# A change to a kernel

A Trainium2 kernel in Tile. Each change is traced through the code before it is run; then its result is given, and at the end why.

## The inputs

From the reference program:

~~~python
D_MODEL = 1024
BATCH = 1
SEQ = 512
DEPTH = 1
GRID_W = 64
CTX_LEN = 256
N_MIXERS = 2
N_A_LAYERS = (DEPTH + N_MIXERS - 1) // N_MIXERS
N_B_LAYERS = DEPTH // N_MIXERS
POOL_WINDOWS = (2, 4, 8, 16)
POOL_GROUPS = 4
POOL_GROUP_DIM = D_MODEL // POOL_GROUPS
NA_HEADS = 16
NA_HEAD_DIM = D_MODEL // NA_HEADS
WIN_H = 8
WIN_W = 16
COL_BAND = 2 * WIN_W
D_FF = 2816
CONV_W = 3
ADA_CHUNKS = 6
EPS = 1e-6
NEG_INF = -1e30
DEPTH_2 = 2
CHUNK = 64
Q_BLOCK = 128
N_HEADS = 16
HEAD_DIM = 64
D_ATT = N_HEADS * HEAD_DIM
SSM_GROUP = 16
D_SSM = D_MODEL
N_GROUPS = D_SSM // SSM_GROUP
STATE = 64
_FF_RAW = -(-8 * D_MODEL // 3)
D_FF_2 = -(-_FF_RAW // 256) * 256
N_FOX = (DEPTH_2 + 1) // 2
N_S5 = DEPTH_2 // 2
DT_MIN = 1e-3
DT_MAX = 1e-1
_drawn_inputs = setup_inputs
def setup_inputs(seed=0):
    out = dict(first_inputs(seed))
    for name, value in second_inputs(seed + 1).items():
        if name != "x":
            out[name + "_2"] = value
    return out
def setup_inputs(seed=0):
    import zlib
    import numpy as np
    out = dict(_drawn_inputs(seed))
    spreads = {}
    factors = {'ffn_conv_b': 3.846,
     'fox_q_gain_2': 4.061,
     'fox_k_gain_2': 4.102,
     's5_lam_re_2': 200.0,
     'mix_post_gain_2': 2.757,
     'ffn_post_gain_2': 3.717,
     's5_log_dt_2': 37.28,
     's5_lam_im_2': 34.456,
     's5_b_re_2': 48.048,
     's5_b_im_2': 48.224,
     's5_c_re_2': 48.864,
     's5_c_im_2': 48.12}
    for name, (base, spread) in spreads.items():
        noise = np.random.default_rng([zlib.crc32(name.encode()), seed]).standard_normal(out[name].shape)
        drawn = base * np.exp(spread * noise) if base else spread * noise
        out[name] = jnp.asarray(drawn.astype(out[name].dtype))
    for name, factor in factors.items():
        out[name] = (out[name] * factor).astype(out[name].dtype)
    return out
~~~

## The kernel

This version passes the check below. Parts that the changes do not touch are left out, as marked.

~~~python
from contextlib import ExitStack
import numpy as np
import concourse.bass as bass
import concourse.tile as tile
from concourse import mybir
from concourse._compat import with_exitstack
F32 = mybir.dt.float32
F32R = mybir.dt.float32r
I32 = mybir.dt.int32
AF = mybir.ActivationFunctionType
ALU = mybir.AluOpType
PSUM = bass.MemoryType.PSUM
S = 512
D = 1024
KD = 8
FF = 2816
EPS = 1e-6
PARTS = (5, 6, 5, 6)
NW = 8
# ... lines 20 to 25 stand in the diff
                  ("ffn_post", 8), ("pool_scale", 8), ("conv_w", 132), ("conv_b", 44),
                  ("pre2", 16), ("post2", 16), ("fpre2", 16), ("fpost2", 16),
# ... lines 28 to 31 left out
class Weights:
    def __init__(self, k, units):
# ... lines 34 to 36 left out
        self.limit = len(units)
    def dma(self):
        while self.nd < min(len(self.units), self.limit) and self.nd - self.np < RAW:
# ... lines 40 to 43 left out
            self.raw.append(t)
            self.nd += 1
    def prep(self, eng=None):
        nc = self.k.nc
        eng = eng or nc.vector
        self.dma()
        t = self.raw.pop(0)
        n = t.shape[1]
        hi = self.k.wp.tile([128, 1024], F32R, name="whi", tag="whi", bufs=NW)[:, :n]
        lo = self.k.wp.tile([128, 1024], F32R, name="wlo", tag="wlo", bufs=NW)[:, :n]
        nc.scalar.activation(hi, t, AF.Copy)
        eng.tensor_tensor(lo, t, hi.bitcast(F32), op=ALU.subtract)
        self.ready.append((hi, lo))
        self.np += 1
        self.dma()
    def fill(self):
        while self.np < min(len(self.units), self.limit, self.freed + NW):
            self.prep()
    def get(self):
        assert self.ready, "weights not ready"
        self.ng += 1
        return self.ready.pop(0)
    def retire(self, n):
        self.freed += n
        assert self.freed <= self.ng
        self.fill()
class Kern:
    def __init__(self, ctx, tc, a):
        self.tc, self.nc, self.a, self.ctx = tc, tc.nc, a, ctx
        nc = self.nc
        self.cp = ctx.enter_context(tc.tile_pool(name="cp", bufs=1))
        self.wp = ctx.enter_context(tc.tile_pool(name="wp", bufs=1))
        self.xp = ctx.enter_context(tc.tile_pool(name="xp", bufs=1))
        self.pp = ctx.enter_context(tc.tile_pool(name="pp", bufs=8, space=PSUM))
        self.sp = None
        self.dram = ctx.enter_context(tc.tile_pool(name="dr", bufs=1, space=bass.MemoryType.DRAM))
        self.bg = []
    def ps(self, name="ps"):
        return self.pp.tile([128, 512], F32, name=name, tag="ps", bufs=8)
    def s(self, name="s", dt=F32):
        return self.sp.tile([128, 512], dt, name=name, tag="s")
    def small(self, shape, name, dt=F32, bufs=2):
        return self.cp.tile(shape, dt, name=name, tag=name, bufs=bufs)
    def col(self, name, i):
        if name == "g2p":
            return self.g2p[:, i:i + 1]
        o, w = _COLS[name]
        assert i < w
        return self.cols[:, o + i:o + i + 1]
# ... lines 93 to 100 left out
    def split(self, src, hi, lo):
        self.nc.scalar.activation(hi, src, AF.Copy)
        self.nc.vector.tensor_tensor(lo, src, hi.bitcast(F32), op=ALU.subtract)
    def consts(self):
        nc = self.nc
        self.cols = self.cp.tile([128, NCOLS], F32, name="cols")
        nc.sync.dma_start(self.cols, self.a["cols"])
        self.ident = self.cp.tile([128, 128], F32, name="ident")
        nc.sync.dma_start(self.ident, self.a["ident"])
        self.ones = self.cp.tile([128, 2], F32, name="ones")
# ... lines 111 to 116 stand in the diff
            t = self.xp.tile([128, S], F32, name=f"x{k}")
            self.nc.sync.dma_start(t, self.a["x"][:, k, :])
            self.x.append(t)
    def sums(self, ps, ssq, tts):
        for t in tts:
# ... lines 122 to 150 stand in the diff
                                  self.ident, start=True, stop=True)
    def boundary(self, fin, post, pre, nxt):
        nc = self.nc
        x = self.x
# ... lines 155 to 171 stand in the diff
                f()
            evac(m, None, p)
            fin.retire(m)
        last = list(range(KD - sk, KD))
        for m in last:
            p = self.ps()
            for f in fin.thunks(m, 0, p):
# ... lines 179 to 279 stand in the diff
        self.bcast(p, rs, (0, 1, 2, 3))
        t = self.s("rsbc")
        self.nc.scalar.activation(t, p, AF.Copy)
        return t
class FFN:
    def __init__(self, k, conv):
        self.k, self.conv = k, conv
        self.rs = None
        self.y = None
    def begin(self):
        k = self.k
        self.gu = [k.w.get() for _ in range(4)]
        self.gp = [k.ps("grp") for _ in range(4)]
    def group(self, kk, h):
        c = slice(0, S) if h is None else (slice(0, HALF), slice(HALF, S))[h]
        uh, ul = self.u
        for (wh, wl), p in zip(self.gu, self.gp):
            w = slice(kk * 128, (kk + 1) * 128)
            self.k.mm3(p[:, c], wh[:, w], wl[:, w], uh[kk][:, c], ul[kk][:, c], kk == 0, kk == KD - 1)
    def up(self, wu, p):
        uh, ul = self.u
# ... lines 301 to 303 left out
    def evac(self, m, pg, pv, quick):
        k, nc = self.k, self.k.nc
        h = k.s("h")
        if self.conv:
            acc = []
            for j, p in ((0, pg), (22, pv)):
                t = k.s("cv")
                nc.scalar.activation(t, p, AF.Identity, bias=k.col("conv_b", j + m),
                                     scale=k.col("conv_w", 44 + j + m))
                nc.vector.scalar_tensor_tensor(t[:, 1:S], p[:, 0:S - 1], k.col("conv_w", j + m), t[:, 1:S],
                                               op0=ALU.mult, op1=ALU.add)
                nc.vector.scalar_tensor_tensor(t[:, 0:S - 1], p[:, 1:S], k.col("conv_w", 88 + j + m),
                                               t[:, 0:S - 1], op0=ALU.mult, op1=ALU.add)
                acc.append(t)
            g = k.s("gl")
            nc.scalar.activation(g, acc[0], AF.Gelu_apprx_tanh)
            v = acc[1]
        else:
            t = k.s("tg")
            nc.vector.tensor_tensor(t, pg, self.rsb, op=ALU.mult)
            g = k.s("sg")
            nc.scalar.activation(g, t, AF.Silu)
            v = k.s("tv")
            nc.vector.tensor_tensor(v, pv, self.rsb, op=ALU.mult)
        (nc.vector if quick else nc.gpsimd).tensor_tensor(h, g, v, op=ALU.mult)
        hh, hl = k.s("hh", F32R), k.s("hl", F32R)
        k.split(h, hh, hl)
        self.h.append((hh, hl))
# ... lines 332 to 371 left out
            p0, p1 = k.ps("py"), k.ps("py")
# ... lines 373 to 381 left out
                p = k.ps("py")
# ... lines 383 to 388 left out
    def thunks(self, m, h, p):
# ... lines 390 to 394 left out
        pc = slice(0, S) if h is None else slice(0, HALF)
        return [self.dthunk(self.fw[m], p[:, pc], j, c, n) for j in range(n)]
    def retire(self, m):
        if m < KD - self.skew:
            self.k.w.retire(1)
        elif m == KD - 1:
            self.k.w.retire(self.skew)
    def fin(self):
        return Fin(self)
class Fin:
# ... lines 405 to 410 left out
    def retire(self, m):
        self.f.retire(m)
    def evac(self, y, c, ps, pc):
        self.f.k.nc.vector.tensor_tensor(y[:, c], y[:, c], ps[:, pc], op=ALU.add)
class Start:
    def __init__(self, k):
        self.k = k
    def issue(self, n):
        k = self.k
        for j, i, kind in self.queue[:n]:
            if j == "w":
                k.w.limit = i
                k.w.dma()
                continue
            if j == "pool":
                t = k.wp.tile([128, 1024], F32, name="poolw", tag="raw", bufs=RAW)
# ... lines 427 to 433 stand in the diff
            t = k.wp.tile([128, 1024], F32, name="ada" + kind, tag=tag, bufs=nb)
            k.nc.sync.dma_start(t, src)
            self.pc[j, i, kind] = [t[:, 0:512], t[:, 512:1024]]
        self.queue = self.queue[n:]
    def dots(self, t, col):
        for i in range(2):
            self.k.nc.vector.tensor_tensor_reduce(out=t[i], in0=t[i], in1=self.csb[i], op0=ALU.mult, op1=ALU.add,
# ... lines 441 to 446 stand in the diff
            self.k.nc.gpsimd.tensor_tensor(t[h], t[h], self.csb[h], op=ALU.mult)
    def pool_sum(self, j, i):
        t = self.pc.pop((j, i, "d"))
        c = j * 8 + 4 + i
        for h in range(2):
            self.k.nc.scalar.activation(t[h], t[h], AF.Copy, accum_out=self.dc[:, h, c:c + 1])
    def pe(self, j, i):
        k, nc = self.k, self.k.nc
        if i in (0, 4):
            self.row[j, i // 4] = k.ps("ar")
        t = self.pc.pop((j, i, "p"))
        p = self.row[j, i // 4]
        w = 512 if i < 4 else 256
        n = 1024 // w
        for h in range(n):
            kk = n * (i % 4) + h
            nc.tensor.matmul(p[0:1, 0:w], self.cs[:, kk:kk + 1], t[h * w // 512][:, h * w % 512:h * w % 512 + w],
                             start=kk == 0, stop=kk == 7)
    def prow(self, j, q=0):
        k = self.k
        self.arow[j, q] = k.s("arow")
        w = 256 if q else 512
        k.nc.scalar.activation(self.arow[j, q][0:1, 0:w], self.row.pop((j, q))[0:1, 0:w], AF.Copy)
    def pcols(self, j, q=0):
        k, nc = self.k, self.k.nc
        p = k.ps("ac")
        r = self.arow.pop((j, q))
        n = 2 if q else 4
        for i in range(n):
            nc.tensor.matmul(p[:, i:i + 1], r[0:1, i * 128:(i + 1) * 128], k.ones[0:1, 0:1], start=True, stop=True)
        c = slice(j * 8 + 4 * q, j * 8 + 4 * q + n)
        nc.vector.tensor_tensor(self.mods[:, c], p[:, 0:n], k.cslice("ada_b")[:, c], op=ALU.add)
    def warm(self, n):
        k = self.k
# ... lines 481 to 489 stand in the diff
        return self.mods[:, j * 8:(j + 1) * 8]
    def sums(self, q):
        k, nc = self.k, self.k.nc
        if self.sp is None:
            self.sp, self.ns = k.ps("sums"), 0
        for t in range(4):
            nc.tensor.matmul(self.sp[:, t:t + 1], q[:, t * 128:(t + 1) * 128], k.ones[:, 0:1],
                             start=self.ns == 0, stop=False, skip_group_check=True)
            self.ns += 1
# ... lines 499 to 506 stand in the diff
        p = self.k.ps("bc")
        self.k.bcast(p, r, range(4))
        return p
    def square(self, i, src, plan):
        k, nc = self.k, self.k.nc
        q = k.s("sq")
        nc.scalar.activation(q, src, AF.Square)
        n = plan[i]
        if n == len(self.sq):
            self.sq.append(q)
        else:
            (nc.vector if n else nc.gpsimd).tensor_tensor(self.sq[n], self.sq[n], q, op=ALU.add)
        if n not in plan[i + 1:]:
            self.late_sums.append(self.sq[n])
    def flush(self):
        for q in self.late_sums:
            self.sums(q)
        self.late_sums = []
    def window(self, i, eng):
        k, nc = self.k, self.k.nc
        g = i // 2
        w = 2 << g
# ... lines 529 to 537 stand in the diff
            tt(out[:, 1:512], u[:, 0:511], u[:, 1:512], op=ALU.add)
            tt(out[:, 0:1], u[:, 0:1], ec[:, 0:1], op=ALU.mult)
        else:
            bufs = list(self.scr[eng])
            a = bufs.pop(0)
            lo, hi = 1, 527
            eng.tensor_copy(a[:, 8:9], u[:, 0:1])
            eng.tensor_copy(a[:, 520:521], u[:, 511:512])
            tt(a[:, 9:520], u[:, 0:511], u[:, 1:512], op=ALU.add)
            d = 1
            while 4 * d < w:
                lo, hi = lo + d, hi - d
                b = bufs.pop(0)
                tt(b[:, lo:hi], a[:, lo - d:hi - d], a[:, lo + d:hi + d], op=ALU.add)
                a = b
                d *= 2
# ... lines 554 to 564 stand in the diff
        for h in range(2):
            hi, src = self.pw[i][0][h], t[:, h * 512:(h + 1) * 512]
            self.k.nc.scalar.activation(hi, src, AF.Copy)
            self.k.nc.gpsimd.tensor_tensor(self.pw[i][1][h], src, hi.bitcast(F32), op=ALU.subtract)
    def run(self, nxt):
# ... lines 570 to 572 left out
        self.pc, self.row, self.arow, self.win = {}, {}, {}, {}
        self.mods = k.cp.tile([128, 48], F32, name="mods")
        self.dc = k.cp.tile([128, 2, 48], F32, name="dc")
        self.cs = k.cp.tile([128, 8], F32, name="cs")
        self.edge = k.cp.tile([128, 64], F32, name="edge")
        self.csb = [k.s("csb") for _ in range(2)]
        nc.sync.dma_start(self.edge, k.a["edge"])
# ... lines 580 to 586 stand in the diff
        self.scr = {}
        for eng in (nc.vector, nc.gpsimd):
            self.scr[eng] = [k.wp.tile([128, 1024], F32, name="win", tag="whi", bufs=NW)[:, 0:528] for _ in range(3)]
            nc.gpsimd.memset(self.scr[eng][0][:, 0:8], 0.0)
            nc.gpsimd.memset(self.scr[eng][0][:, 521:528], 0.0)
        mw = k.small([128, 8], "mw", bufs=1)
# ... lines 593 to 598 left out
        for h in range(2):
            cb.append(k.ps("cb"))
            nc.tensor.matmul(cb[h], k.row1, k.crow[h][0:1, :], start=True, stop=True)
        self.warm(14)
        self.sq = []
# ... lines 604 to 610 left out
        def pe(j, i):
            self.pe(j, i)
            self.issue(2)
        r = self.root()
        pe(1, 0)
        bc = self.bcast(r)
        bcs = k.s("bcs")
        nc.scalar.activation(bcs, bc, AF.Copy)
        pe(1, 1)
        xr = self.xr = [k.s("xr") for i in range(KD)]
# ... lines 621 to 626 stand in the diff
        self.dve(1, 2)
        for i in (0, 1):
            self.window(i, nc.vector)
        self.dve(1, 3)
        self.pe(1, 4)
        pe(1, 3)
# ... lines 633 to 642 stand in the diff
        self.window(5, nc.vector)
        self.dve(0, 2)
# ... lines 645 to 649 left out
        gm = k.small([128, 8], "gm", bufs=1)
        nsh = k.small([128, 8], "nsh", bufs=1)
        nc.vector.scalar_tensor_tensor(gm, self.mod(1), 1.0, mw, op0=ALU.add, op1=ALU.mult)
        self.prow(0)
# ... lines 654 to 660 stand in the diff
        pe(2, 0)
        pe(2, 1)
        self.warm(2)
        self.pool_split(0)
        self.pool_split(1)
        y = [None] * KD
        z = [None] * KD
        self.sq = []
        def pool_mm(g):
            wh, wl = self.pw[g // 2]
            r = []
            for mt in range(2):
                p = k.ps("pp")
                for kt in range(2):
                    o = slice(kt * 256 + mt * 128, kt * 256 + mt * 128 + 128)
# ... lines 676 to 698 left out
        for i in range(KD + 1):
            if i < KD:
# ... lines 701 to 712 left out
        yev(r)
        self.prow(2)
# ... lines 715 to 726 stand in the diff
        bc = self.bcast(r)
# ... lines 728 to 774 stand in the diff
        nxt.u = (uh, ul)
        self.warm(4)
        for i in range(KD):
            b = sh2[:, i:i + 1]
            nc.scalar.activation(uh[i], xr[i], AF.Identity, bias=b)
            if i + 1 < KD:
                u1(i + 1)
            nc.vector.scalar_tensor_tensor(ul[i], xr[i], b, uh[i].bitcast(F32), op0=ALU.add, op1=ALU.subtract)
            nxt.group(i, None)
            if i == 3:
                k.w.limit = len(k.w.units)
                k.w.fill()
        k.bg += [lambda kk=kk: self.late(kk) for kk in range(9)]
        k.g2p = k.cp.tile([128, 8], F32, name="g2p")
    def late(self, n):
        k, nc = self.k, self.k.nc
        if n:
            self.dots(self.pc.pop(n - 1), 40 + n - 1)
        if n < 8:
            self.pc[n] = [k.s("ada5") for _ in range(2)]
# ... lines 795 to 801 stand in the diff
        self.k, self.z, self.perm = k, z, perm
        self.skew, self.y = 4, None
        self.w, self.p, self.done = {}, {}, {}
# ... lines 805 to 808 left out
    def mv(self, t, h):
        if not self.perm:
            return t if h is None else t[:, h * HALF:(h + 1) * HALF]
        if h is None:
            return t
        return t.rearrange("p (t j) -> p t j", t=8)[:, :, h * 32:(h + 1) * 32]
    def thunks(self, m, h, p, n=KD):
# ... lines 816 to 828 left out
    def retire(self, m):
        if m < KD - self.skew:
            self.k.w.retire(1)
        elif m == KD - 1:
            self.k.w.retire(self.skew)
    def evac(self, y, c, ps, pc):
        if self.perm:
            nj = (pc.stop - pc.start) // 8
            o = y[:, c].rearrange("p (j t) -> p j t", t=8)
            i = ps[:, pc].rearrange("p (t j) -> p j t", j=nj)
            self.k.nc.scalar.activation(o, i, AF.Copy)
        else:
            self.k.nc.scalar.activation(y[:, c], ps[:, pc], AF.Copy)
class Fox:
    def __init__(self, k):
        self.k = k
        self.rs = None
# ... lines 846 to 848 left out
        self.gp = [k.ps("grp") for _ in range(4)]
    def group(self, kk, h):
        uh, ul = self.u
        mm = self.k.nc.tensor.matmul
        for t in ((0, 1), (2, 3))[h] if h is not None else range(4):
            tc = slice(t * 128, (t + 1) * 128)
            for c in range(2):
                wh, wl = self.gu[2 * c + kk // 4]
                ws = slice((kk % 4) * 256, (kk % 4 + 1) * 256)
                out = self.gp[t][:, c * 256:(c + 1) * 256]
                first, last = kk == 0, kk == KD - 1
                mm(out, uh[kk][:, tc], wh[:, ws], start=first and c == 0, stop=False, skip_group_check=True)
                mm(out, uh[kk][:, tc], wl[:, ws], start=False, stop=False, skip_group_check=True)
                mm(out, ul[kk][:, tc], wh[:, ws], start=False, stop=last, skip_group_check=True)
# ... lines 863 to 868 left out
    def tok(self, us, t, out, n=256):
        uh, ul = self.u
# ... lines 871 to 881 left out
                p = k.ps("pc")
# ... lines 883 to 895 left out
    def qk_ev(self, pr):
        k, nc = self.k, self.k.nc
        def ev(t, p):
            if t == 0:
                self.qr[pr] = [k.s("qr") for _ in range(2)]
            o = self.qr[pr][t // 2][:, (t % 2) * 256:(t % 2 + 1) * 256]
            nc.scalar.activation(o, p, AF.Copy, scale=self.rs[:, t:t + 1])
# ... lines 903 to 905 left out
    def qk_norm(self, pr):
        k, nc = self.k, self.k.nc
        ss = k.small([128, 16], "qss", bufs=2)
        r = k.small([128, 16], "qrn", bufs=2)
        qr = self.qr[pr]
        for i in range(2):
            q = k.s("qsq")
# ... lines 913 to 920 stand in the diff
    def qk_tr(self, pr):
        k, nc = self.k, self.k.nc
        qr = self.qr.pop(pr)
        out = []
        for j in range(2):
# ... lines 926 to 930 left out
            g = (self.qg8 if j == 0 else k.col("kg", 0))
            nc.scalar.activation(hi, p, AF.Copy, scale=g)
            nc.vector.scalar_tensor_tensor(lo, p, g, hi.bitcast(F32), op0=ALU.mult, op1=ALU.subtract)
# ... lines 934 to 956 left out
        nc.scalar.activation(e, e, AF.Exp, scale=-1.0)
# ... lines 958 to 963 left out
        nc.scalar.activation(e, c, AF.Copy, scale=-1.0)
# ... lines 965 to 971 left out
    SEG = ((0, 0, 128), (0, 128, 384), (1, 0, 384), (2, 0, 512))
# ... lines 973 to 987 left out
    def sc(self, h):
# ... lines 989 to 997 left out
        nm = k.small([128, 4], "nm", bufs=2)
# ... lines 999 to 1022 left out
    def tr(self, h):
        k, nc = self.k, self.k.nc
        s3 = self.p.pop(h)
        ps = [k.ps("ptr") for _ in range(3)]
        pt = [k.s("pT") for _ in range(3)]
        for j in range(4):
            i, o = ((0, 0), (1, 0), (2, 0), (1, 384))[j]
            for b in range(j, 4):
                si, c0, _ = self.SEG[b]
# ... lines 1032 to 1097 left out
        nc.vector.tensor_scalar(self.hrs, self.rs, 0.5, None, op0=ALU.mult)
# ... lines 1099 to 1117 left out
        for kind, i in (("q", 3), ("v", 1), ("q", 4), ("q", 5), ("g", 0), ("v", 2), ("q", 6), ("v", 3),
                        ("q", 7), ("g", 1), ("g", 2), ("g", 3)):
# ... lines 1120 to 1160 left out
class S5Prep:
# ... lines 1162 to 1170 left out
        self.st, self.bc = {}, {}
# ... lines 1172 to 1186 left out
    def init0(self):
# ... lines 1188 to 1202 left out
        dt, lr, th = w[:, 0:32], w[:, 32:64], w[:, 64:96]
# ... lines 1204 to 1225 left out
        nc.scalar.activation(sn, sn, AF.Sin, scale=-1.0, bias=self.hpi)
        nc.vector.tensor_tensor(self.pr, self.pr, sn, op=ALU.mult)
        self.rv = []
# ... lines 1229 to 1233 left out
    def init2(self):
        k, nc = self.k, self.k.nc
        tt = nc.vector.tensor_tensor
# ... lines 1237 to 1241 left out
        tt(t[1], lre, lre, op=ALU.mult)
        tt(t[2], lim, lim, op=ALU.mult)
        tt(t[1], t[1], t[2], op=ALU.add)
        nc.vector.reciprocal(t[1], t[1])
        tt(t[2], nre, lre, op=ALU.mult)
        tt(t[3], aim, lim, op=ALU.mult)
        tt(t[2], t[2], t[3], op=ALU.add)
        tt(self.zr, t[2], t[1], op=ALU.mult)
        tt(t[2], aim, lre, op=ALU.mult)
        tt(t[3], nre, lim, op=ALU.mult)
        tt(t[2], t[2], t[3], op=ALU.subtract)
        tt(self.zi, t[2], t[1], op=ALU.mult)
    def elem(self, i):
# ... lines 1255 to 1262 left out
        bc = self.bc.pop(i)
# ... lines 1264 to 1301 left out
    def mats(self, i):
# ... lines 1303 to 1308 left out
        for h in range(2):
            hr = slice(64 * h, 64 * h + 64)
            for ri, c in ((0, cr), (1, ci)):
                src = c[hr].rearrange("p (r x) -> p r x", r=2)[:, :, 16:144]
# ... lines 1313 to 1337 left out
class S5:
    def __init__(self, k, prep):
        self.k, self.prep = k, prep
# ... lines 1341 to 1343 left out
        self.gp = [k.ps("grp") for _ in range(4)]
    group = FFN.group
# ... lines 1346 to 1378 left out
    def sv(self, m):
# ... lines 1380 to 1393 left out
        tt, gt = nc.vector.tensor_tensor, nc.gpsimd.tensor_tensor
        ar, ai, br, bi = a[:, 0:256], a[:, 256:512], b[:, 0:256], b[:, 256:512]
        tt(ar, vr, c, op=ALU.mult)
        tt(br, vi, s, op=ALU.mult)
        tt(ai, vi, c, op=ALU.mult)
        tt(bi, vr, s, op=ALU.mult)
        tt(ar, ar, br, op=ALU.add)
        tt(ai, ai, bi, op=ALU.subtract)
# ... lines 1402 to 1411 left out
        tt(w1, bi, s, op=ALU.mult)
        tt(w2, bi, c, op=ALU.mult)
# ... lines 1414 to 1458 left out
        nc.scalar.activation(t, p, AF.Tanh, scale=0.5)
        nc.vector.scalar_tensor_tensor(t, t, 1.0, y, op0=ALU.add, op1=ALU.mult)
        hi, lo = k.s("zh", F32R), k.s("zl", F32R)
        nc.scalar.activation(hi, t, AF.Copy, scale=0.5)
# ... lines 1463 to 1465 left out
    def run(self):
# ... lines 1467 to 1480 left out
        gw, gp = [], []
# ... lines 1482 to 1534 left out
        for _ in range(n):
# ... lines 1536 to 1540 left out
def prestart(k, nxt, pre):
    nc = k.nc
    nxt.begin()
    uh = [k.s("uh", F32R) for _ in range(KD)]
    ul = [k.s("ul", F32R) for _ in range(KD)]
    nxt.u = (uh, ul)
    ssq = k.s("ssq2")
    for i in range(KD):
        g = k.col(*pre(i))
        nc.scalar.activation(uh[i], k.x[i], AF.Copy, scale=g)
        nc.vector.scalar_tensor_tensor(ul[i], k.x[i], g, uh[i].bitcast(F32), op0=ALU.mult, op1=ALU.subtract)
        if i == 0:
            nc.scalar.activation(ssq, k.x[i], AF.Square)
        else:
            q = k.s("sq")
            nc.scalar.activation(q, k.x[i], AF.Square)
            nc.gpsimd.tensor_tensor(ssq, ssq, q, op=ALU.add)
        nxt.group(i, None)
# ... lines 1559 to 1566 stand in the diff
    units = []
    for ph in phases:
        if ph == "p1":
            units += ffn_units(a["f1_up"], [a["f1_d%d" % p] for p in range(len(PARTS))])
        if ph == "m0":
            units += list_units(a["fox_qk"], 8, 2)[:4] + [a["fox_v0"][:, :816], a["fox_v0"][:, 816:1632],
                                                           a["fox_v0"][:, 1632:]]
            for kind, i in (("q", 2), ("q", 3), ("v", 1), ("q", 4), ("q", 5), ("g", 0), ("v", 2), ("q", 6),
                            ("v", 3), ("q", 7), ("g", 1), ("g", 2), ("g", 3)):
                t = {"q": a["fox_qk"], "v": a["fox_v"], "g": a["fox_g"]}[kind]
                i = i - 1 if kind == "v" else i
# ... lines 1578 to 1586 left out
    with tc.manual_schedule():
        k.consts()
        k.sp = ctx.enter_context(tc.tile_pool(name="sp", bufs=NSLOT))
# ... lines 1590 to 1626 left out
        o.post = lambda j: ("g2p", j)
    if ph[0] == "m":
        o = Fox(k) if i == 0 else S5(k, k.prep)
        o.pre, o.post = (lambda j: ("pre2", i * 8 + j)), (lambda j: ("post2", i * 8 + j))
    if ph[0] == "w":
        o = FFN(k, False)
        o.pre, o.post = (lambda j: ("fpre2", i * 8 + j)), (lambda j: ("fpost2", i * 8 + j))
# ... lines 1634 to 1653 left out
def down_units(w):
    out = []
    h0 = 0
    for n in PARTS:
        b = np.asarray(w)[h0 * 128:(h0 + n) * 128].reshape(n, 128, 8, 128).transpose(2, 1, 0, 3)
        out.append(np.ascontiguousarray(b.reshape(8, 128, n * 128)))
        h0 += n
    return out
def ssm_order():
    return np.arange(128).reshape(8, 16).T.ravel()
def tok_units(w):
    w = np.asarray(w)
    return w.reshape(8, 128, w.shape[1]).transpose(1, 0, 2).reshape(128, -1)
def sq_units(w):
    return np.ascontiguousarray(np.asarray(w).reshape(8, 128, 8, 128).transpose(2, 1, 0, 3).reshape(8, 128, 1024))
def host_arrays(ins):
    f = {}
    w = np.asarray(ins["ada_w"])[0].reshape(1024, 6, 1024)[:, :5]
# ... lines 1672 to 1679 stand in the diff
                                     .transpose(0, 3, 1, 2, 4).reshape(2, 128, 1024))
    t = np.arange(S)
    e = np.zeros((4, 16), np.float32)
    for g, w in enumerate((2, 4, 8, 16)):
        r = w / (np.minimum(t + w // 2, S) - np.maximum(t - w // 2, 0)).astype(np.float32)
        e[g, :8], e[g, 8:] = r[:8], r[-8:]
    f["edge"] = np.ascontiguousarray(np.broadcast_to(e.reshape(1, 64), (128, 64)))
    w = np.asarray(ins["ffn_w_up"])[0]
    f["f1_up"] = up_units(w[:, :FF], w[:, FF:])
    for p, d in enumerate(down_units(np.asarray(ins["ffn_w_down"])[0])):
# ... lines 1690 to 1741 left out
~~~

## The check

Each version is built for the chip and then run in the instruction-level simulator with its race detector on. The run must end, and the outputs must be finite and agree with the reference within bounds. A version can fail by a data race, a semaphore race, a deadlock, NaN or inf, wrong values, a read of memory that it has not written, or a refusal by the build. The simulator fills memory that was never written with NaN and refuses most reads of bytes that still belong to an earlier tile. Tile gives a tile its slot at its first write; tiles of one tag take their slots in the order in which the code first writes them, while other ready work may be reordered; a deadlock over slots is found when the kernel is built.

## Change 1, to the kernel above

~~~diff
--- before.py
+++ after.py
@@ -20,6 +20,7 @@
 RAW = 3
 NSLOT = 51
 HALF = 256
+I_SUM, I_BC = 4, 9
 _COLS = {}
 _n = 0
 for _name, _w in (("c", 8), ("ada_b", 48), ("mix_pre", 8), ("mix_post", 8), ("ffn_pre", 8),
@@ -111,6 +112,8 @@
         nc.gpsimd.memset(self.ones, 1.0)
         self.row1 = self.cp.tile([1, 128], F32, name="row1")
         nc.gpsimd.memset(self.row1, 1.0)
+        self.mhalf = self.cp.tile([128, 16], F32, name="mhalf")
+        nc.gpsimd.memset(self.mhalf, -0.5)
     def load_x(self):
         self.x = []
         for k in range(KD):
@@ -122,29 +125,9 @@
             self.nc.tensor.matmul(ps[:, t:t + 1], ssq[:, t * 128:(t + 1) * 128], self.ones[:, 0:1],
                                   start=True, stop=True)
     def rsqrt(self, src, n, out, mean, eps):
-        nc = self.nc
-        nm = f"nr{n}"
-        v = self.small([128, n], nm + "v")
-        w = self.small([128, n], nm + "w")
-        i = self.small([128, n], nm + "i", I32)
-        ts, tt, stt = nc.vector.tensor_scalar, nc.vector.tensor_tensor, nc.vector.scalar_tensor_tensor
-        th = [
-            lambda: ts(v, src, mean, eps, op0=ALU.mult, op1=ALU.add),
-            lambda: ts(w, src, 0.5 * mean, 0.5 * eps, op0=ALU.mult, op1=ALU.add),
-            lambda: ts(i, v.bitcast(I32), 1, None, op0=ALU.logical_shift_right),
-            lambda: ts(i, i, -1, 0x5F3759DF - 2 ** 31, op0=ALU.mult, op1=ALU.add),
-        ]
-        cur = i.bitcast(F32)
-        for it in range(3):
-            t = self.small([128, n], nm + f"t{it}")
-            y = out if it == 2 else self.small([128, n], nm + f"y{it}")
-            th += [
-                lambda t=t, cur=cur: tt(t, cur, cur, op=ALU.mult),
-                lambda t=t: tt(t, t, w, op=ALU.mult),
-                lambda t=t, y=y, cur=cur: stt(y, t, 1.5, cur, op0=ALU.subtract, op1=ALU.mult),
-            ]
-            cur = y
-        return th
+        v = self.small([128, n], f"rv{n}")
+        self.nc.vector.tensor_scalar(v, src, mean, eps, op0=ALU.mult, op1=ALU.add)
+        self.nc.gpsimd.tensor_tensor(out, v, self.mhalf[:, 0:n], op=ALU.pow)
     def bcast(self, ps, r, tts):
         for t in tts:
             self.nc.tensor.matmul(ps[:, t * 128:(t + 1) * 128], r[:, t:t + 1].to_broadcast([128, 128]),
@@ -155,17 +138,18 @@
         sk = fin.skew
         y = [self.s(f"y{m}") if fin.y is None else fin.y[m] for m in range(KD)]
         ssq = self.s("ssq")
+        q7 = self.s("q7")
         H = (slice(0, HALF), slice(HALF, S))
         def evac(m, h, ps):
             c = slice(0, S) if h is None else H[h]
             pc = slice(0, S) if h is None else slice(0, HALF)
             fin.evac(y[m], c, ps, pc)
-            if m == 0:
-                nc.scalar.activation(ssq[:, c], y[m][:, c], AF.Square)
+            if m in (0, KD - 1):
+                nc.scalar.activation((q7 if m else ssq)[:, c], y[m][:, c], AF.Square)
                 return
             q = self.s("sq")
             nc.scalar.activation(q[:, c], y[m][:, c], AF.Square)
-            (nc.gpsimd if h is None else nc.vector).tensor_tensor(ssq[:, c], ssq[:, c], q[:, c], op=ALU.add)
+            nc.gpsimd.tensor_tensor(ssq[:, c], ssq[:, c], q[:, c], op=ALU.add)
         for m in range(KD - sk):
             p = fin.psum(m)
             for f in fin.thunks(m, None, p):
@@ -179,101 +163,107 @@
                 f()
             evac(m, 0, p)
         sps = self.ps("sums")
-        bps = self.ps("bc")
+        bps = [self.ps("bc"), None]
         r1 = self.small([128, 4], "r1")
+        def stats(h):
+            for i, q in enumerate((ssq, q7)):
+                for t in (2 * h, 2 * h + 1):
+                    nc.tensor.matmul(sps[:, t:t + 1], q[:, t * 128:(t + 1) * 128], self.ones[:, 0:1],
+                                     start=i == 0 and t == 2 * h, stop=i == 1, skip_group_check=True)
+        def root(h):
+            c = slice(2 * h, 2 * h + 2)
+            self.rsqrt(sps[:, c], 2, r1[:, c], 1.0 / D, EPS)
+        xt = {}
+        if nxt is not None:
+            uh = [self.s("uh", F32R) for _ in range(KD)]
+            ul = [self.s("ul", F32R) for _ in range(KD)]
+            nxt.u = (uh, ul)
+            ssq2 = self.s("ssq2")
+        def stage(n):
+            if n < 16:
+                h, k = divmod(n, 8)
+                xt[n] = self.s("xt")
+                nc.vector.scalar_tensor_tensor(xt[n][:, H[h]], y[k][:, H[h]], self.col(*post(k)), bps[h][:, H[h]],
+                                               op0=ALU.mult, op1=ALU.mult)
+            if 1 <= n < 17:
+                h, k = divmod(n - 1, 8)
+                c = H[h]
+                xk = x[k][:, c]
+                eng = nc.gpsimd if nxt is None and h and k in (0, 1, 3, 5, 6) else nc.vector
+                eng.tensor_tensor(xk, xk, xt.pop(n - 1)[:, c], op=ALU.add)
+                if nxt is None:
+                    (nc.sync, nc.scalar)[k % 2].dma_start(self.a["out"][:, k, c], xk)
+                else:
+                    nc.scalar.activation(uh[k][:, c], xk, AF.Copy, scale=self.col(*pre(k)))
+                    if k == 0:
+                        nc.scalar.activation(ssq2[:, c], xk, AF.Square)
+                    else:
+                        q = self.s("sq")
+                        nc.scalar.activation(q[:, c], xk, AF.Square)
+                        nc.gpsimd.tensor_tensor(ssq2[:, c], ssq2[:, c], q[:, c], op=ALU.add)
+            if 2 <= n and nxt is not None:
+                h, k = divmod(n - 2, 8)
+                c = H[h]
+                nc.vector.scalar_tensor_tensor(ul[k][:, c], x[k][:, c], self.col(*pre(k)), uh[k][:, c].bitcast(F32),
+                                               op0=ALU.mult, op1=ALU.subtract)
+        def group(n):
+            if nxt is not None:
+                nxt.group(n % 8, n // 8)
         b = []
-        bev = []
+        bev = {}
         for m in last:
             p = self.ps()
             th = fin.thunks(m, 1, p)
             b += th
-            bev.append((len(b) - 1, m, p))
-        i_sum, i_bc = min(5, len(b) - 1), min(17, len(b) - 1)
+            bev[len(b) - 1] = m, p
+        n = 0
         for i, f in enumerate(b):
             f()
-            if i == i_sum:
-                self.sums(sps, ssq, (0, 1))
-                for g in self.rsqrt(sps[:, 0:2], 2, r1[:, 0:2], 1.0 / D, EPS):
-                    g()
-            for j, m, p in bev[:-1]:
-                if j == i:
-                    evac(m, 1, p)
+            if i == I_SUM:
+                stats(0)
+                root(0)
+            if i in bev:
+                m, p = bev[i]
+                evac(m, 1, p)
+                if m < KD - 1:
                     fin.retire(m)
-            if i == i_bc:
-                self.bcast(bps, r1, (0, 1))
-        ssq2 = self.s("ssq2")
+            if i == I_BC:
+                self.bcast(bps[0], r1, (0, 1))
+            if i > I_BC and (i - I_BC) % 3 == 1 and n < 8:
+                stage(n)
+                n += 1
         if nxt is not None:
             nxt.begin()
-            uh = [self.s("uh", F32R) for _ in range(KD)]
-            ul = [self.s("ul", F32R) for _ in range(KD)]
-            nxt.u = (uh, ul)
-        bpb = self.ps("bcB")
-        def st1(h, k):
-            c = H[h]
-            bp = bps if h == 0 else bpb
-            t = self.s("xt")
-            g = self.col(*post(k))
-            nc.vector.scalar_tensor_tensor(t[:, c], y[k][:, c], g, bp[:, c], op0=ALU.mult, op1=ALU.mult)
-            nc.vector.tensor_tensor(x[k][:, c], x[k][:, c], t[:, c], op=ALU.add)
-        def st2(h, k):
-            c = H[h]
-            if nxt is None:
-                nc.sync.dma_start(self.a["out"][:, k, c], x[k][:, c])
-                return
-            g = self.col(*pre(k))
-            nc.scalar.activation(uh[k][:, c], x[k][:, c], AF.Copy, scale=g)
-            nc.vector.scalar_tensor_tensor(ul[k][:, c], x[k][:, c], g, uh[k][:, c].bitcast(F32),
-                                           op0=ALU.mult, op1=ALU.subtract)
-            if k == 0:
-                nc.scalar.activation(ssq2[:, c], x[k][:, c], AF.Square)
-            else:
-                q = self.s("sq")
-                nc.scalar.activation(q[:, c], x[k][:, c], AF.Square)
-                nc.gpsimd.tensor_tensor(ssq2[:, c], ssq2[:, c], q[:, c], op=ALU.add)
-        def grp(k, h):
-            if nxt is not None:
-                nxt.group(k, h)
-        st1(0, 0)
-        st1(0, 1)
-        st2(0, 0)
-        evac(bev[-1][1], 1, bev[-1][2])
-        st1(0, 2)
-        st2(0, 1)
-        grp(0, 0)
-        grp(1, 0)
-        self.sums(sps, ssq, (2, 3))
-        nr = self.rsqrt(sps[:, 2:4], 2, r1[:, 2:4], 1.0 / D, EPS)
-        for k in (2, 3, 4, 5):
-            for g in nr[:3]:
-                g()
-            nr = nr[3:]
-            st1(0, k + 1)
-            st2(0, k)
-        for g in nr:
-            g()
-        for k in (2, 3, 4):
-            grp(k, 0)
-        self.bcast(bpb, r1, (2, 3))
-        grp(5, 0)
-        st1(0, 7)
-        st2(0, 6)
-        grp(6, 0)
-        st1(1, 0)
-        st2(0, 7)
-        grp(7, 0)
-        for k in range(KD):
-            if k < KD - 1:
-                st1(1, k + 1)
-            st2(1, k)
-            grp(k, 1)
+        done = 0
+        def both():
+            nonlocal n, done
+            stage(n)
+            n += 1
+            if done < n - 2:
+                group(done)
+                done += 1
+        bps[1] = self.ps("bcB")
+        if nxt is not None:
+            both()
+        stats(1)
+        root(1)
+        g0 = done
+        while n < 18:
+            both()
+            if done == g0 + 2 or n == 8:
+                if g0 is not None and (done >= g0 + 2 or n == 8):
+                    self.bcast(bps[1], r1, (2, 3))
+                    g0 = -100
         fin.retire(KD - 1)
         if nxt is None:
             return
+        while done < 16:
+            group(done)
+            done += 1
         sp2 = self.ps("sums2")
         self.sums(sp2, ssq2, (0, 1, 2, 3))
         rs = self.small([128, 4], "rs")
-        for g in self.rsqrt(sp2[:, 0:4], 4, rs, 1.0 / D, EPS):
-            g()
+        self.rsqrt(sp2[:, 0:4], 4, rs, 1.0 / D, EPS)
         nxt.rs = rs
     def rs_bc(self, rs):
         p = self.ps("bc2")
@@ -427,7 +417,10 @@
                 k.nc.sync.dma_start(t, k.a["pool"][i])
                 self.pw[i] = t
                 continue
-            src = k.a["ada_q"][j, i - 4] if i >= 4 else k.a["ada_" + kind][j, i]
+            if kind == "e":
+                src = k.a["ada_e"][i]
+            else:
+                src = k.a["ada_q"][j, i - 4] if i >= 4 else k.a["ada_" + kind][j, i]
             tag, nb = ("wlo", NW) if kind == "d" or i >= 4 else ("whi", NW)
             if (j, i) in ((1, 0), (1, 1), (1, 2), (0, 1), (0, 2), (0, 3)) and kind == "p":
                 tag, nb = "raw", RAW
@@ -441,6 +434,8 @@
                                                   scale=1.0, scalar=0.0, accum_out=self.dc[:, i, col:col + 1])
     def dve(self, j, i):
         self.dots(self.pc.pop((j, i, "d")), j * 8 + 4 + i)
+    def dve3(self, i):
+        self.dots(self.pc.pop((3, i, "e")), 24 + i)
     def pool(self, j, i):
         t = self.pc[j, i, "d"]
         for h in range(2):
@@ -481,9 +476,9 @@
         p = k.ps("warm")
         for _ in range(n):
             k.nc.tensor.matmul(p[:, 0:128], k.ident, k.ident, start=True, stop=True)
-    def dcols(self, j, n):
+    def dcols(self, j, a, b=8):
         nc = self.k.nc
-        c = slice(j * 8 + 8 - n, j * 8 + 8)
+        c = slice(j * 8 + a, j * 8 + b)
         nc.vector.tensor_tensor(self.mods[:, c], self.dc[:, 0, c], self.dc[:, 1, c], op=ALU.add)
         nc.vector.tensor_tensor(self.mods[:, c], self.mods[:, c], self.k.cslice("ada_b")[:, c], op=ALU.add)
     def mod(self, j):
@@ -499,8 +494,7 @@
     def root(self):
         k = self.k
         r = k.small([128, 4], "rs")
-        for g in k.rsqrt(self.sp[:, 0:4], 4, r, 1.0 / D, EPS):
-            g()
+        k.rsqrt(self.sp[:, 0:4], 4, r, 1.0 / D, EPS)
         self.sp = None
         return r
     def bcast(self, r):
@@ -529,9 +523,6 @@
         tt = eng.tensor_tensor
         u = self.xr[i]
         out = k.s("win")
-        if eng is nc.gpsimd:
-            uw = k.s("uw")
-            nc.scalar.activation(uw, u, AF.Copy, scale=float(w))
         e = w // 2
         ec = self.edge[:, 16 * g:16 * g + 16]
         if w == 2:
@@ -554,11 +545,14 @@
             tt(out, a[:, 8 - d:520 - d], a[:, 8 + d:520 + d], op=ALU.add)
             tt(out[:, 0:e], out[:, 0:e], ec[:, 0:e], op=ALU.mult)
             tt(out[:, 512 - e:512], out[:, 512 - e:512], ec[:, 16 - e:16], op=ALU.mult)
-        if eng is nc.gpsimd:
-            tt(out, out, uw, op=ALU.subtract)
-        else:
+        if eng is nc.vector:
             eng.scalar_tensor_tensor(out, u, -float(w), out, op0=ALU.mult, op1=ALU.add)
         self.win[i] = out
+    def minus(self, i):
+        k, nc = self.k, self.k.nc
+        uw = k.s("uw")
+        nc.scalar.activation(uw, self.xr[i], AF.Copy, scale=float(2 << i // 2))
+        nc.gpsimd.tensor_tensor(self.win[i], self.win[i], uw, op=ALU.subtract)
     def pool_split(self, i):
         t = self.pw[i]
         self.pw[i] = [[self.k.s("pw", F32R) for _ in range(2)] for _ in range(2)]
@@ -580,7 +574,8 @@
         pd = lambda j: [(j, i, kind) for i in range(4) for kind in "pd"]
         pq = lambda j: [(j, 0, "p"), (j, 2, "d"), (j, 1, "p"), (j, 3, "d"), (j, 2, "p"), (j, 4, "p"), (j, 3, "p"), (j, 5, "p")]
         self.queue = pq(1) + pq(0) + [("pool", 0, ""), ("pool", 1, "")] + pd(2)
-        self.queue += pd(4) + [("w", i + 1, "") for i in range(3)] + pd(3)
+        self.queue += pq(4) + [("w", i + 1, "") for i in range(3)]
+        self.queue += [(3, 0, "e"), (3, 1, "e"), (3, 4, "p"), (3, 2, "e"), (3, 5, "p"), (3, 3, "e"), (3, 2, "d"), (3, 3, "d")]
         x = k.x
         self.issue(6)
         self.sp = None
@@ -621,6 +616,7 @@
         for i in (6, 4, 7):
             nc.gpsimd.tensor_tensor(xr[i], x[i], bcs, op=ALU.mult)
             self.window(i, nc.gpsimd)
+        self.minus(6)
         pe(1, 2)
         for i in (0, 1, 2, 3, 5):
             nc.vector.tensor_tensor(xr[i], x[i], bc, op=ALU.mult)
@@ -633,10 +629,12 @@
         self.pe(1, 5)
         self.prow(1)
         self.prow(1, 1)
+        self.minus(4)
         pe(0, 0)
         self.pcols(1)
         self.pcols(1, 1)
-        self.dcols(1, 2)
+        self.dcols(1, 6)
+        self.minus(7)
         for i in (2, 3):
             self.window(i, nc.vector)
         pe(0, 1)
@@ -654,7 +652,7 @@
         self.prow(0, 1)
         self.pcols(0)
         self.pcols(0, 1)
-        self.dcols(0, 2)
+        self.dcols(0, 6)
         sh = self.mod(0)
         nc.vector.tensor_scalar(nsh, sh, -1.0, None, op0=ALU.mult)
         self.issue(2)
@@ -715,12 +713,10 @@
         self.flush()
         self.dve(2, 2)
         self.dve(2, 3)
-        for i in range(1, 4):
+        r = self.root()
+        for i in (2, 3):
             self.pool(4, i)
-            self.pool_sum(4, i)
-        r = self.root()
         self.pcols(2)
-        self.dve(4, 0)
         gp = k.small([128, 8], "gp", bufs=1)
         self.dcols(2, 4)
         nc.vector.tensor_tensor(gp, self.mod(2), k.cslice("mix_post"), op=ALU.mult)
@@ -728,47 +724,52 @@
         pe(4, 0)
         pe(4, 1)
         self.issue(len(self.queue))
-        self.pool(3, 0)
         self.sq = []
-        for i in range(KD):
-            t = k.s("xt")
-            nc.vector.scalar_tensor_tensor(t, y[i], gp[:, i:i + 1], bc, op0=ALU.mult, op1=ALU.mult)
-            nc.vector.tensor_tensor(x[i], x[i], t, op=ALU.add)
-            if i in (1, 2):
+        t = {}
+        for i in range(KD + 1):
+            if i < KD:
+                t[i] = k.s("xt")
+                nc.vector.scalar_tensor_tensor(t[i], y[i], gp[:, i:i + 1], bc, op0=ALU.mult, op1=ALU.mult)
+            if i == 0:
+                continue
+            nc.vector.tensor_tensor(x[i - 1], x[i - 1], t.pop(i - 1), op=ALU.add)
+            if i in (1, 2, 3, 4):
                 self.pe(4, 1 + i)
-            elif i == 3:
-                self.pe(3, 0)
             if i == 6:
                 self.prow(4)
-            if i == 7:
-                self.pe(3, 1)
-            self.square(i, x[i], (0, 0, 0, 0, 0, 0, 0, 1))
-        self.pe(3, 2)
+            self.square(i - 1, x[i - 1], (0, 0, 0, 0, 0, 0, 0, 1))
+            if i in (2, 3):
+                self.pool_sum(4, i)
+        self.dve3(0)
+        self.dve3(1)
+        self.prow(4, 1)
+        k.w.prep(nc.gpsimd)
+        self.pcols(4)
+        self.pcols(4, 1)
         self.flush()
+        self.dve3(2)
+        r = self.root()
         k.w.prep(nc.gpsimd)
         k.w.prep(nc.gpsimd)
-        self.pool_sum(3, 0)
-        self.dve(3, 1)
-        self.dve(3, 2)
-        r = self.root()
-        self.pcols(4)
-        self.warm(4)
+        self.pe(3, 4)
         bc = self.bcast(r)
-        self.pe(3, 3)
-        self.prow(3)
-        self.dcols(4, 4)
+        self.pe(3, 5)
+        self.prow(3, 1)
+        self.dcols(4, 6)
         gm2 = k.small([128, 8], "gm2", bufs=1)
         nc.vector.scalar_tensor_tensor(gm2, self.mod(4), 1.0, k.cslice("ffn_pre"), op0=ALU.add, op1=ALU.mult)
+        self.dve3(3)
+        self.dve(3, 2)
         self.dve(3, 3)
+        k.w.limit = 4
+        k.w.prep()
         def u1(i):
             nc.vector.scalar_tensor_tensor(xr[i], x[i], gm2[:, i:i + 1], bc, op0=ALU.mult, op1=ALU.mult)
         u1(0)
-        self.pcols(3)
-        self.dcols(3, 4)
+        self.pcols(3, 1)
+        self.dcols(3, 0, 4)
+        self.dcols(3, 6)
         sh2 = self.mod(3)
-        k.w.limit = 4
-        k.w.prep()
-        k.w.prep(nc.gpsimd)
         uh = [k.s("uh", F32R) for _ in range(KD)]
         ul = [k.s("ul", F32R) for _ in range(KD)]
         nxt.begin()
@@ -795,7 +796,7 @@
             for i in range(2):
                 nc.sync.dma_start(self.pc[n][i], k.a["ada_l"][n][:, i * 512:(i + 1) * 512])
         if n == 8:
-            self.dcols(5, 8)
+            self.dcols(5, 0)
             nc.vector.tensor_tensor(k.g2p, self.mod(5), k.cslice("ffn_post"), op=ALU.mult)
 class OutProj:
     def __init__(self, k, z, perm):
@@ -913,8 +914,7 @@
             nc.vector.tensor_tensor(q, qr[i], qr[i], op=ALU.mult)
             nc.vector.tensor_reduce(ss[:, 8 * i:8 * i + 8], q.rearrange("p (a d) -> p a d", d=64),
                                     axis=mybir.AxisListType.X, op=ALU.add)
-        for g in k.rsqrt(ss, 16, r, 1.0 / 64, EPS):
-            g()
+        k.rsqrt(ss, 16, r, 1.0 / 64, EPS)
         for i in range(2):
             v = qr[i].rearrange("p (a d) -> p a d", d=64)
             nc.vector.tensor_tensor(v, v, r[:, 8 * i:8 * i + 8, None].to_broadcast([128, 8, 64]), op=ALU.mult)
@@ -1559,8 +1559,7 @@
     sp2 = k.ps("sums2")
     k.sums(sp2, ssq, (0, 1, 2, 3))
     nxt.rs = k.small([128, 4], "rs")
-    for g in k.rsqrt(sp2[:, 0:4], 4, nxt.rs, 1.0 / D, EPS):
-        g()
+    k.rsqrt(sp2[:, 0:4], 4, nxt.rs, 1.0 / D, EPS)
 @with_exitstack
 def body(ctx, tc, a, phases):
     k = Kern(ctx, tc, a)
@@ -1672,8 +1671,9 @@
     f["ada_p"] = np.ascontiguousarray(w[:, :, :512].reshape(4, 2, 128, 5, 512).transpose(3, 0, 2, 1, 4)
                                       .reshape(5, 4, 128, 1024))
     f["ada_d"] = np.ascontiguousarray(w[:, :, 512:].transpose(1, 2, 0).reshape(5, 4, 128, 1024))
-    f["ada_q"] = np.ascontiguousarray(w[:, :2, 512:768].reshape(2, 4, 128, 2, 256).transpose(3, 0, 2, 1, 4)
-                                      .reshape(2, 2, 128, 1024))
+    f["ada_e"] = np.ascontiguousarray(w[:, 3, :512].T.reshape(4, 128, 1024))
+    f["ada_q"] = np.ascontiguousarray(w[:, :, 512:768].reshape(2, 4, 128, 5, 256).transpose(3, 0, 2, 1, 4)
+                                      .reshape(5, 2, 128, 1024))
     f["ada_l"] = np.ascontiguousarray(np.asarray(ins["ada_w"])[0][:, 5120:].T.reshape(8, 128, 1024))
     f["c_row"] = np.ascontiguousarray(np.asarray(ins["c"]).reshape(1, 1024))
     f["pool"] = np.ascontiguousarray(np.asarray(ins["pool_w"])[0].reshape(2, 2, 2, 128, 256)
~~~

### Trace

1. The diff, hunk by hunk.
- Constants `I_SUM, I_BC = 4, 9`.
- `mhalf` [128,16] F32, memset to -0.5 on GpSimd.
- `rsqrt`: the Newton chain becomes one VectorE `tensor_scalar` into tag `rv{n}` and one GpSimd `pow`.
- `boundary`: new `q7` tile; `stats`, `root`, `stage`, `both`; PSUM `sps`, `bps[0]`, `bps[1]`; all "xt", "uh", "ul" work moves.
- `issue`: new kind "e" reading `ada_e`; `dve3`; `dcols(j, a, b)`.
- `root`, `qk_norm`, `prestart`: callers of the new `rsqrt`.
- `window`/`minus`: the "uw" subtraction is split off.
- `run`: new queue, reordered pe/prow/pcols/dve/prep calls.
- `host_arrays`: `ada_e` added, `ada_q` widened to five chunks.

2. `rsqrt`. `v = src*mean + eps` on VectorE, with PSUM or SBUF source and SBUF output. Then `gpsimd.tensor_tensor(out, v, self.mhalf[:, 0:n], op=ALU.pow)`. Does GpSimd touch PSUM? No: `v`, `mhalf` and every `out` (`r1`, `rs`, `r`) come from `cp`. The widths are 2, 4 and 16, all within 16. The value is (mean square + eps)^-0.5, as before. `mhalf` is written in `consts`, before any caller. The Trainium skill does not say whether GpSimd implements pow, so this stays a small residual risk.

3. `stats(h)`. Do its flags damage a live sum? For h=0, the t=0 matmul with `ssq` starts and clears the bank's bits. The t=1 matmul finds a clear bit and overwrites. The two `q7` matmuls then add. For h=1, t=2 starts and clears all bits, but the data in columns 0 and 1 stays, as the Trainium skill's PSUM page says that only bits are cleared. Column 3 overwrites, then both add. Nothing adds to columns 0 and 1 afterwards. The sums are right.

4. `q7` coverage. `evac(7, 0, p)` writes columns 0:256 in the half-0 loop, before `stats(0)`. `evac(7, 1, p)` writes 256:512 at the last thunk through `if i in bev`, before `stats(1)`. `ssq` starts at m=0 and takes m=1..6. The eight squares are each counted once.

5. Modulation columns. `pq(4)` supplies p 0..5 and d 2,3. `pcols(4)` fills 32..35, `pcols(4, 1)` fills 36,37, and `dcols(4, 6)` fills 38,39 from `pool_sum(4, 2)` and `pool_sum(4, 3)`. For j=3, `dve3(0..3)` fills `dc` 24..27, `pcols(3, 1)` fills 28,29, and `dve(3, 2)`, `dve(3, 3)` fill 30,31. `dcols(3, 0, 4)` and `dcols(3, 6)` cover the matching ranges. Every column has one writer before `mod(3)` and `mod(4)`.

6. Host layout. `w[:, 3, :512].T` is [512,1024], reshaped to (4,128,1024): output column on the partition, contraction along the row, as `dots` against `csb` needs. `ada_q` transposes to (5,2,128,4,256), then (5,2,128,1024), and `k.a["ada_q"][j, i - 4]` is in range for j=3,4.

7. Slots at the end of `run`. The tail of "whi" is four p tiles for j=4 and four e tiles, which is eight. The four preps take the slots of (4,0..3), whose readers `pe(4, 0..3)` come earlier in the code. In "wlo" the tail is (4,2,d), (4,3,d), (4,4,p), (4,5,p), then four tiles for j=3; the four preps take the first four, all read before. Four explicit preps remain: three within limit 3, then `k.w.limit = 4` and one more. No cycle shows here.

8. `minus(6)`, `minus(4)` and `minus(7)` each follow the window that sets `self.win[i]`, and `xr[i]` is already written by GpSimd. The expression is w*u subtracted, as before.

9. `boundary`, the b loop. The stage condition is `i > I_BC and (i - I_BC) % 3 == 1 and n < 8`, so i = 10, 13, 16, 19, 22, 25, 28, 31. For the FFN finisher, `return [... for j in range(n)]` gives n thunks per m. If n is the last part's 6 and its skew is 4 (the setting is left out), len(b) = 24 and the stages run at 10, 13, 16, 19, 22, so n = 5.

10. Is `bps[1]` written before `stage(8)` in that case? The first `both()` runs stage(5), n = 6, group(0), done = 1. Then `g0 = 1`. The loop runs stage(6), n = 7, done = 2; then stage(7), n = 8, done = 3 = g0 + 2, and `self.bcast(bps[1], r1, (2, 3))` runs. Stage(8) follows. This case closes.

11. The OutProj finisher has `self.skew` = 4 and `def thunks(self, m, h, p, n=KD)`. Its body is left out; the default n = KD = 8 indicates one thunk per contraction tile, so len(b) = 4*8 = 32 and the last index is 31. All eight stages run inside the loop and n = 8 on exit.

12. The code then runs `bps[1] = self.ps("bcB")` and, with `nxt` set, `both()`, which calls `stage(8)`. There `divmod(8, 8)` gives h=1, k=0, and VectorE reads `bps[h][:, H[h]]`, which is `bps[1][:, 256:512]`. No instruction has written that tile: its only writer is `self.bcast(bps[1], r1, (2, 3))`, further down in the while loop. `root(1)`, which produces the value to broadcast, has not been issued either.

13. Does the `n == 8` test rescue it? It is tested only after a `both()` inside the while loop; by then n is 10. The test `done == g0 + 2` fires later still. With n = 7 on exit, the first `both()` makes n = 8 outside the loop and the next runs stage(8) before the test, so that fails too. With `nxt` set, the exit count must be at most 6, so len(b) at most 28. With no `nxt`, an exit count of 8 fails the same way, since the first `both()` is stage(8).

14. Could OutProj give fewer than 29 thunks? That would need fewer than eight thunks for a half-1 tile. `self.done` hints at partly finished tiles, but the half-1 PSUM tiles are made freshly inside `boundary` by `p = self.ps()`, so no earlier partial result can sit in them. A thunk that bundles contraction tiles is not excluded by the printed lines.

15. Weighing. The start-up rewiring and `stats` close. The riskiest access is the VectorE read of `bps[1]` in `stage(8)`. With 24 thunks `bcast` comes first; with the 32 that `n=KD` and skew 4 indicate for a mixer's boundary, the read precedes any write. The forecast is a read of PSUM that was never written. The doubt left is the omitted thunk body, and to a lesser degree pow on GpSimd.

Verdict before the run: it reads memory that it has not written, or goes out of bounds (chance of passing: 36 in 100).

### Result

The version read memory that it had not written, or went out of bounds.

~~~text
RuntimeError: Attempt to read data for psum tensor bcB_7943 (id: 310) accessed memory that's potentially conflicting with
  - pog_7437 (line 83, id: 288)
~~~

## Trying a fix

Steps 12 and 13 found this fault: bcB_7943 (id 310) is the bps[1] that stage(8) reads before its bcast, and pog_7437 (line 83, id 288) is the earlier PSUM tile on those bytes. The n == 8 test must precede both().

~~~diff
--- before.py
+++ after.py
@@ -244,5 +244,5 @@
                 done += 1
         bps[1] = self.ps("bcB")
-        if nxt is not None:
+        if nxt is not None and n < 8:
             both()
         stats(1)
@@ -250,9 +250,8 @@
         g0 = done
         while n < 18:
+            if g0 is not None and (done >= g0 + 2 or n == 8):
+                self.bcast(bps[1], r1, (2, 3))
+                g0 = None
             both()
-            if done == g0 + 2 or n == 8:
-                if g0 is not None and (done >= g0 + 2 or n == 8):
-                    self.bcast(bps[1], r1, (2, 3))
-                    g0 = -100
         fin.retire(KD - 1)
         if nxt is None:
~~~

The loop is entered with n at most 8, and its test now runs before stage(8), so stats(1), root(1) and bcast all come first, with or without nxt. With g0 at None the broadcast occurs once. PSUM then holds sps, two broadcasts and four grp tiles, seven of eight. The remaining risk is a later fault in left-out mixer code or in slot order, since the first run stopped at this boundary. Chance of passing: 80 in 100.

The patched version passed the check.

The run confirms that the patch closes the reported read and that nothing else fails; it does not show the thunk count, and the patched version was not run on a chip. The patch cures the fault. When the `b` loop ends with n = 8, it gives up the groups that the change issued between `stage(7)` and the broadcast; `stage(8)` itself needs `stats(1)`, `root(1)` and the broadcast, so it had no overlap with them to lose. Another place to mend is ahead of the loop: `group(0)` and `group(1)` could precede the broadcast. The single broadcast was not tested alone.

## Why change 1 failed

From n = 8 on `stage` reads `bps[1]`, whose only writer is the broadcast, so the broadcast must be issued before any stage with n >= 8. Before the change the order was fixed: `self.bcast(bpb, r1, (2, 3))` stood ahead of `st1(1, 0)`, whatever the number of thunks. A chip would be harmed too: the code multiplies `y` by PSUM contents that are not this broadcast, giving wrong `x`. That this boundary has 32 thunks is likely; the thunk body is not printed.

The trace in hindsight. Steps 11 to 13 decided it. The count of 32 rested on the omitted `thunks` body, as steps 11 and 14 said; the message fits it, without printing it.

Step 13's "the exit count must be at most 6, so len(b) at most 28" recounts correctly: the seventh stage falls at i = 28, so 28 thunks give 6. Step 9's 24 rested on an omitted setting.

The pow doubt of steps 2 and 15 came to nothing in the check: the patched version keeps that line and passed.

To carry over. When a fixed order of producer and consumers becomes a counter-driven loop shared by several callers, compute the counter on entry for each caller's length and check that the producer is issued before the first consumer in each.
